# A hybrid transformer block with top-4 mixture of experts and gated embedding

A Trainium2 kernel in raw Bass, and a series of changes to it. Each change is traced through the code, then its result is given.

The kernel runs the mixing stage, top-4 routing, 32 experts in blocks of 64 token slots, and a gated embedding with a final norm on five concurrently running engine programs. The sync engine streams weights into the SBUF `arena`, whose bytes are reused from stage to stage; the tensor engine multiplies and transposes into PSUM, and the scalar and vector engines evacuate and post-process. The gpsimd engine gathers rows for each expert block and scatters the results with an accumulating DMA into `acc_rows`. In the last stage the sync engine loads `acc_rows` back into `hf` one 128-row tile at a time, along with `wg`, `gf_bc` and `pp`. Order between engines and DMAs comes from explicit counting semaphores, raised with `then_inc` or `sem_inc` and awaited with `wait_ge`.

## The inputs

The reference program's inputs, by name, type and shape:

~~~text
x: float32 [1, 512, 1024]
p: float32 [1, 1, 512, 256]
g_mix: float32 [1, 1024]
w_in: float32 [1, 1024, 4608]
w_out_a: float32 [1, 512, 1024]
w_out_b: float32 [1, 512, 1024]
w_out: float32 [1, 1024, 1024]
sgu_norm: float32 [1, 512]
sgu_w: float32 [1, 8, 128, 128]
sgu_b: float32 [1, 8, 128]
g_moe: float32 [1, 1024]
w_router: float32 [1, 1024, 32]
b_router: float32 [1, 32]
w1: float32 [1, 32, 1024, 2048]
b1: float32 [1, 32, 2048]
w2: float32 [1, 32, 1024, 1024]
b2: float32 [1, 32, 1024]
g_ple: float32 [1, 1024]
w_ple_gate: float32 [1, 1024, 1024]
w_ple_proj: float32 [1, 256, 1024]
g_final: float32 [1024]
~~~

## The kernel

This version passes the check below. Parts that the changes do not touch are left out, as marked.

~~~python
from contextlib import ExitStack
import concourse.bass as bass
from concourse import mybir
ALU = mybir.AluOpType
ACT = mybir.ActivationFunctionType
F32 = mybir.dt.float32
BF16 = mybir.dt.bfloat16
I32 = mybir.dt.int32
U32 = mybir.dt.uint32
AX_X = mybir.AxisListType.X
P = 128
EPS = 1e-6
SWIGLU_ALPHA = 1.702
SWIGLU_LIMIT = 7.0
TOP_K = 4
SLOTS = 64
SGU_CHUNK = 64
def hybrid_block(nc, x, p, g_mix, w_in, w_out_a, w_out_b, w_out, sgu_norm, sgu_w, sgu_b, g_moe, w_router,
                 b_router, w1, b1, w2, b2, g_ple, w_ple_gate, w_ple_proj, g_final, out, dbg=None):
    T, D = x.shape[1], x.shape[2]
    NT = T // P
    KD = D // P
    WIDTH = w_out_a.shape[1]
    KW = WIDTH // P
    HD = 64
    HP = WIDTH // (2 * HD)
    GROUPS = sgu_w.shape[1]
    E = w_router.shape[2]
    DE = w2.shape[2]
    PLE = p.shape[3]
    KP = PLE // P
    MAX_BLOCKS = (E * (SLOTS - 1) + T * TOP_K) // SLOTS
    NG = MAX_BLOCKS + 1
    ROWS = T + SLOTS
    CH = KD * WIDTH
    assert CH == 4096 and D == 1024 and DE == 1024 and NT == 4 and E == 32
    with ExitStack() as ctx:
        def sb(name, shape, dt=F32):
            return ctx.enter_context(nc.sbuf_tensor(name, shape, dt))
        def sem(name):
            return ctx.enter_context(nc.semaphore(name))
        c_rows = nc.dram_tensor("c_rows", (T, D), F32).ap()
        acc_rows = nc.dram_tensor("acc_rows", (ROWS, D), F32).ap()
        pp_rows = nc.dram_tensor("pp_rows", (T, D), F32).ap()
        acc_halves = acc_rows.rearrange("r (h n) -> (r h) n", h=2)
        arena = sb("arena", [P, 11 * CH])
        def chunk(i, lo=0, n=CH):
            return arena[:, i * CH + lo:i * CH + lo + n]
# ... lines 49 to 106 left out
        ATT = (NT + 3 + 2 + 1) * P
# ... lines 108 to 112 left out
        top_v = sb("top_v", [P, NT, 8])
        top_i = sb("top_i", [P, NT, 8], U32)
        top_f = sb("top_f", [P, NT, 8])
        onehot = xT[:, :, :].rearrange("p k s -> p (k s)").rearrange("p (t k e) -> p t k e", t=NT, k=TOP_K)
        mask = sb("mask", [P, NT, E])
        mask_b = sb("mask_b", [P, NT, E], BF16)
        gates = sb("gates", [P, NT, TOP_K])
        gsum = sb("gsum", [P, NT])
        grec = sb("grec", [P, NT])
        nmax = sb("nmax", [P, NT])
        n_blk = sb("n_blk", [P, 2, E])
        cum_f = sb("cum_f", [P, E + 1])
        heavy = sb("heavy", [P, 6, E])
        n_heavy = sb("n_heavy", [P, 8])
        base64 = sb("base64", [P, E])
        zeros_e = sb("zeros_e", [P, E])
        posm = sb("posm", [P, NT, E])
        pos = sb("pos", [P, NT * TOP_K])
        pos_i = sb("pos_i", [P, 3, NT * TOP_K], I32)
        pos_f = sb("pos_f", [P, 2, NT * TOP_K])
        tab_t = xT[:, 0:2, :]
        ps = ctx.enter_context(nc.psum_tensor("ps", [P, 8, 512], F32))
        s = {n: sem(n) for n in (
            "small_in", "g_bc_in", "wm_in", "bias_in", "x_again", "const_dve", "const_pool", "ident_ok",
            "sq_done", "rms_ok", "sqrt_done", "xn_ok", "xT_tr", "aT_act", "aT_dve", "wm_tr", "wmT_ok",
            "unit_done", "evac_act", "evac_dve", "z_done", "tri_done",
            "abs_ok", "ln_ok", "exp_ok", "sp_ok", "sp_masked", "w_ok", "w_masked",
            "ln_stats", "ln_std", "vs_ok", "ob_ok", "ob_tmp", "merged_ok", "oa_ok",
            "h_ok", "h_sq", "h_var", "h_std", "c_ok", "c_tr", "cT_ok", "logit_done", "c_written", "acc_done",
            "top_ok", "gexp_ok", "mask_ok", "rank_done", "route_ok", "table_done", "tables_ok",
            "dve_step", "act_step", "pool_step", "bias_ok",
            "tx_done", "xg_in", "xT_ok", "hA_done", "hB_done", "glu_ok", "sig_ok", "act_ok",
            "tA_done", "actT_ok", "mm2lo_done", "y_done", "y_ok", "y_free", "sel_ok", "moe_step", "tx_turn", "dma_turn",
            "p_in", "p_tr", "pT_ok", "pp_done", "pp_ok", "pp_written", "pp_in", "ple_in", "t_sq", "t_var", "t_std", "t_rec",
            "h_tr", "hT_act", "hT_dve",
            "pg_done", "pg_sig", "h2_ok", "f_sq", "f_var", "f_std", "out_ok", "out_written",
        )}
        PIECES = 12
        piece_in = [sem(f"piece_in_{j}") for j in range(4)]
        x_in = [sem(f"x_in_{t}") for t in range(NT)]
        ring_in = {c: sem(f"ring_in_{c}") for c in (2, 3, 6, 7)}
        GROUP_BUF = {"q": 2, "k": 3, "v": 6, "vs": 7, "u": 2, "ga0": 3, "ga1": 6, "gb0": 7, "gb1": 2,
                     "woa": 3, "wob": 2, "wo0": 7, "wo1": 6}
        LOAD_ORDER = ["q", "k", "v", "vs", "u", "ga0", "ga1", "gb0", "gb1", "woa", "wo1", "wo0", "wob"]
        COLS = {"q": 0, "k": 1, "v": 2, "u": 3, "vs": 4, "ga0": 5, "ga1": 6, "gb0": 7, "gb1": 8}
        fill = [(g, j) for g in ("vs", "u", "ga0", "ga1", "gb0", "gb1") for j in range(4)]
        units = [(g, j) for g in ("q", "k", "v") for j in range(4)]
        pe_plan = [("unit", u) for u in units]
        PER = len(fill) // HP // 2
        for hp in range(HP):
            pe_plan.append(("z", hp))
            pe_plan += [("unit", u) for u in fill[2 * PER * hp:2 * PER * hp + PER]]
            pe_plan.append(("tri", hp))
            pe_plan += [("unit", u) for u in fill[2 * PER * hp + PER:2 * PER * (hp + 1)]]
            pe_plan.append(("unit", ("out", hp)))
            if hp == 2:
                pe_plan += [("unit", ("sv", j)) for j in range(GROUPS // 2)]
            if hp == 0:
                pe_plan.append(("ln", 0))
        pe_plan += [("unit", ("woa", j)) for j in range(KD)] + [("unit", ("wob", j)) for j in range(KD)]
        units = [a for k, a in pe_plan if k == "unit"]
        MIX_UNITS = len(units)
        units += [("wo", j) for j in range(2 * NT)]
        ON_ACT = ("q", "v", "vs", "u", "ga0", "ga1", "gb0", "gb1", "out")
        evac_of, counts = {}, {"evac_act": 0, "evac_dve": 0}
        for u in units:
            e = "evac_act" if u[0] in ON_ACT else "evac_dve"
# ... lines 180 to 182 left out
        def unit_bank(u):
            return ps[:, 6 + (unit_no[u] - 1) % 2, :]
# ... lines 185 to 194 left out
        def tr_bank(t):
            return 6 * (t % 2)
        def logit_ps(t):
            return ps[:, 3 if t == NT - 1 else 2, t * E:(t + 1) * E]
        def ring_wait(eng, g):
            eng.wait_ge(ring_in[GROUP_BUF[g]], ring_count[g])
        OFF = {0: 0, 1: 512, 3: 896, 2: 1024}
        w_in_v = w_in[0].rearrange("(k p) n -> p k n", p=P)
        def ring_view(g, k=KD):
            return chunk(GROUP_BUF[g]).rearrange("p (k n) -> p k n", k=k)
# ... lines 205 to 212 left out
        wg = w1_buf[0][0]
        pp = chunk(8).rearrange("p (t n) -> p t n", t=NT)
        gf_bc = chunk(2, 0, 1024)
        hf = chunk(4).rearrange("p (t c) -> p t c", t=NT)
        hT = [chunk(5, 1024 * t, 1024).rearrange("p (k t) -> p k t", k=KD) for t in range(NT)]
        outs_sb = chunk(6).rearrange("p (t c) -> p t c", t=NT)
        sg = [chunk(7, 1024 * i, 1024) for i in range(2)]
        acc_in = [sem(f"acc_in_{t}") for t in range(NT)]
        block = ctx.enter_context(nc.Block())
        @block.sync
        def _(sp):
# ... lines 224 to 255 left out
                load_group(g)
            sp.wait_ge(s["unit_done"], unit_no[("out", HP - 1)])
            for t in range(NT):
                sp.dma_start(xs[:, t, :], x_v[:, t, :]).then_inc(s["x_again"], 16)
            load_group(LOAD_ORDER[-1])
            sp.wait_ge(s["ob_ok"], GROUPS // 2)
            sp.dma_start(wproj, w_ple_proj[0].rearrange("(k p) n -> p k n", p=P)).then_inc(s["p_in"], 16)
            sp.dma_start(p_sb, p[0, 0].rearrange("(t p) d -> p t d", p=P)).then_inc(s["p_in"], 16)
            def load_expert(pos_, e, par, first, w1a_free, w1b_free, w2lo_free, w2hi_free):
                free = {0: w1a_free, 4: w1b_free, 8: w2lo_free, 10: w2hi_free}
                for j in range(PIECES):
                    if j in free:
                        free[j]()
                    if j >= 3:
                        sp.wait_ge(piece_in[(j - 3) % 4], 16 * (3 * pos_ + (j - 3) // 4 + 1))
                    elif not first:
                        sp.wait_ge(piece_in[(j + 1) % 4], 16 * (3 * pos_))
                    if j < 8:
                        k = slice(2 * (j % 4), 2 * (j % 4) + 2)
                        dst, src = w1_buf[par][j // 4][:, k, :], w1_v[:, e, k, DE * (j // 4):DE * (j // 4 + 1)]
                    else:
                        k = 2 * (j % 2)
                        dst = (w2lo_buf[par] if j < 10 else w2hi_buf)[:, k:k + 2, :]
                        src = w2_v[:, e, 2 * (j - 8):2 * (j - 8) + 2, :]
                    sp.dma_start(dst, src).then_inc(piece_in[j % 4], 16)
            load_expert(0, 0, 0, True,
                        lambda: sp.wait_ge(s["merged_ok"], KD),
                        lambda: sp.wait_ge(s["unit_done"], unit_no[("wob", KD - 1)]),
                        lambda: sp.wait_ge(s["unit_done"], unit_no[("wob", KD - 1)]),
                        lambda: sp.wait_ge(s["pp_done"], NT))
            def h_left():
                sp.wait_ge(s["unit_done"], len(units))
                sp.wait_ge(s["acc_done"], 16 * (NT + 1))
                sp.wait_ge(s["xg_in"], 16)
                sp.wait_ge(s["c_ok"], NT)
            def pp_left():
                sp.wait_ge(s["pp_ok"], NT)
                sp.dma_start(pp_rows.rearrange("(t p) n -> p t n", p=P), pp_out).then_inc(s["pp_written"], 16)
                sp.wait_ge(s["pp_written"], 16)
            cum1 = [None]
            def first_done():
                cum1[0] = sp.value_load(cum_i[0:1, 1:2], min_val=1, max_val=MAX_BLOCKS)
                sp.wait_ge(s["y_done"], cum1[0])
            load_expert(1, 1, 1, False, h_left, pp_left,
                        lambda: sp.wait_ge(s["tables_ok"], 1), first_done)
            with sp.Fori(1, E // 2) as i:
                for par in range(2):
                    two_back = sp.value_load(cum_i[0:1, bass.ds(2 * i + par - 1, 1)], min_val=1, max_val=MAX_BLOCKS)
                    one_back = sp.value_load(cum_i[0:1, bass.ds(2 * i + par, 1)], min_val=1, max_val=MAX_BLOCKS)
                    expert = sp.value_load(perm_i[0:1, bass.ds(2 * i + par, 1)], min_val=0, max_val=E - 1)
                    load_expert(2 * i + par, expert, par, False,
                                lambda: sp.wait_ge(s["hA_done"], two_back),
                                lambda: sp.wait_ge(s["hB_done"], two_back),
                                lambda: sp.wait_ge(s["mm2lo_done"], two_back),
                                lambda: sp.wait_ge(s["y_done"], one_back))
            e30 = sp.value_load(cum_i[0:1, E - 1:E], min_val=1, max_val=MAX_BLOCKS)
            sp.wait_ge(s["hA_done"], e30)
            sp.dma_start(w1_buf[0][0], w_ple_gate[0].rearrange("(k p) n -> p k n", p=P)).then_inc(s["ple_in"], 16)
            sp.wait_ge(s["hB_done"], e30)
            sp.dma_start(gf_bc, g_final.rearrange("(a d) -> a d", a=1).to_broadcast([P, D])).then_inc(s["ple_in"], 16)
            nb = sp.value_load(cum_i[0:1, E:E + 1], min_val=1, max_val=MAX_BLOCKS)
            sp.wait_ge(s["acc_done"], 16 * (NT + 1) + nb * 16)
            for t in range(NT):
                sp.dma_start(hf[:, t, :], acc_rows[t * P:(t + 1) * P, :]).then_inc(acc_in[t], 16)
            sp.wait_ge(s["mm2lo_done"], e30)
            sp.dma_start(pp, pp_rows.rearrange("(t p) n -> p t n", p=P)).then_inc(s["pp_in"], 16)
            for t in range(NT):
                for n in range(2):
                    sl = slice(512 * n, 512 * n + 512)
                    sp.wait_ge(s["out_ok"], 2 * t + n + 1)
                    sp.dma_start(out_v[:, t, sl], outs_sb[:, t, sl]).then_inc(s["out_written"], 16)
            sp.wait_ge(s["out_written"], 32 * NT)
        @block.tensor
        def _(pe):
            def wait_unit_bank(u):
                n = unit_no[u]
                if n > 2:
                    e, c = evac_of[units[n - 3]]
                    pe.wait_ge(s[e], c)
            pe.wait_ge(s["ident_ok"], 1)
            for t in range(NT):
                pe.wait_ge(s["xn_ok"], t + 1)
                for k in range(KD):
                    last = pe.transpose(ps[:, k, t * P:(t + 1) * P], xs[:, t, k * P:(k + 1) * P], ident[:, :])
            last.then_inc(s["xT_tr"], 1)
            pe.wait_ge(s["aT_act"], KD // 2)
            pe.wait_ge(s["aT_dve"], KD // 2)
            pe.wait_ge(s["wm_in"], 16)
            for g in range(GROUPS):
                last = pe.transpose(ps[:, g // 4, (g % 4) * P:(g % 4 + 1) * P], wm_raw[:, g, :], ident[:, :])
            last.then_inc(s["wm_tr"], 1)
            def product_T(u, w, j, rhs, nk):
                for k in range(nk):
                    last = pe.matmul(unit_bank(u), w[:, k, j * P:(j + 1) * P], rhs[:, k, :],
                                     start=(k == 0), stop=(k == nk - 1))
                return last
            def unit(u):
                g, j = u
                wait_unit_bank(u)
# ... lines 355 to 436 left out
            def c_transposes(t):
                pe.wait_ge(s["c_ok"], t + 1)
                for k in range(KD):
                    last = pe.transpose(ps[:, k // 4, (k % 4) * P:(k % 4 + 1) * P], xs[:, t, k * P:(k + 1) * P],
                                        ident[:, :])
                last.then_inc(s["c_tr"], 1)
            def logits(t):
                pe.wait_ge(s["cT_ok"], t + 1)
                for k in range(KD):
                    last = pe.matmul(logit_ps(t), cT[:, k, :], w_router_sb[:, k, :],
                                     start=(k == 0), stop=(k == KD - 1))
                last.then_inc(s["logit_done"], 1)
# ... lines 449 to 461 left out
            c_transposes(3)
            pe.wait_ge(s["p_in"], 32)
            pe.wait_ge(s["h_ok"], 2 * NT)
            for k in range(KP):
                for t in range(NT):
                    last = pe.transpose(ps[:, 6 + k, t * P:(t + 1) * P], p_sb[:, t, k * P:(k + 1) * P], ident[:, :])
            last.then_inc(s["p_tr"], 1)
            logits(3)
            pe.wait_ge(s["mask_ok"], 2)
# ... lines 471 to 477 left out
            last.then_inc(s["rank_done"], 1)
            pe.wait_ge(s["pT_ok"], 1)
            for t in range(NT):
                if t > 1:
                    pe.wait_ge(s["pp_ok"], t - 1)
                for n in range(2):
                    for k in range(KP):
                        last = pe.matmul(ps[:, 4 + 2 * (t % 2) + n, :], pT[:, k, t * P:(t + 1) * P],
                                         wproj[:, k, n * 512:(n + 1) * 512], start=(k == 0), stop=(k == KP - 1))
                last.then_inc(s["pp_done"], 1)
            for j in range(NT * TOP_K):
                if j % TOP_K == 0:
# ... lines 490 to 493 left out
            def x_transposes():
                for k in range(KD):
                    last = pe.transpose(ps[:, 3, k * SLOTS:(k + 1) * SLOTS], xg[0:SLOTS, k * P:(k + 1) * P],
                                        ident[0:SLOTS, 0:SLOTS])
                last.then_inc(s["tx_done"], 1)
            def act_transposes(g, b):
                pe.wait_ge(s["act_ok"], 2 * g + b + 1)
                for c in range(2):
                    last = pe.transpose(ps[:, 4 + b, c * P:(c + 1) * P], glu[:, b, c * P:(c + 1) * P], ident[:, :])
                last.then_inc(s["tA_done"], 1)
            pe.wait_ge(s["xg_in"], 16)
            x_transposes()
            def experts_block(g, e, par):
# ... lines 507 to 521 left out
                act_transposes(g, 0)
                pe.wait_ge(s["xg_in"], 16 * g + 32)
                pe.sem_inc(s["tx_turn"], 1)
                x_transposes()
# ... lines 526 to 530 left out
                for b in range(2):
                    pe.wait_ge(s["actT_ok"], 2 * g + b + 1)
                    w2 = (w2lo_buf[par], w2hi_buf)[b]
                    for k in range(4):
# ... lines 535 to 538 left out
                        for half in range(2):
                            last = pe.matmul(ps[64 * half:64 * half + 64, 2, :],
                                             actT[:, b, k % 2, 64 * (k // 2):64 * (k // 2) + 64],
                                             w2[:, k, 512 * half:512 * half + 512],
                                             start=False, stop=(b == 1 and k == 3), skip_group_check=True)
                    last.then_inc(s["mm2lo_done" if b == 0 else "y_done"], 1)
            with pe.Fori(0, E // 2) as i:
                for par in range(2):
                    e = 2 * i + par
                    first = pe.value_load(cum_i[0:1, bass.ds(e, 1)], min_val=0, max_val=MAX_BLOCKS)
                    end = pe.value_load(cum_i[0:1, bass.ds(e + 1, 1)], min_val=1, max_val=MAX_BLOCKS)
                    with pe.Fori(first, end) as g:
                        experts_block(g, e, par)
            def h_transposes(t):
                pe.wait_ge(acc_in[t], 16)
                if t > 1:
                    pe.wait_ge(s["hT_act"], t - 1)
                    pe.wait_ge(s["hT_dve"], t - 1)
                for k in range(KD):
                    last = pe.transpose(ps[:, tr_bank(t) + k // 4, (k % 4) * P:(k % 4 + 1) * P],
                                        hf[:, t, k * P:(k + 1) * P], ident[:, :])
                last.then_inc(s["h_tr"], 1)
            def gate(t):
                pe.wait_ge(s["hT_act"], t + 1)
                pe.wait_ge(s["hT_dve"], t + 1)
                for n in range(2):
                    if t:
                        pe.wait_ge(s["pg_sig"], 2 * (t - 1) + n + 1)
                    for k in range(KD):
                        last = pe.matmul(ps[:, 2 + n, :], hT[t][:, k, :], wg[:, k, n * 512:(n + 1) * 512],
                                         start=(k == 0), stop=(k == KD - 1))
                    last.then_inc(s["pg_done"], 1)
            h_transposes(0)
            pe.wait_ge(s["ple_in"], 32)
            for t in range(NT):
                if t + 1 < NT:
                    h_transposes(t + 1)
                gate(t)
        @block.scalar
        def _(act):
            for t in range(NT):
                act.wait_ge(x_in[t], 16)
                act.activation(junk, xs[:, t, :], ACT.Square, accum_out=small[:, t:t + 1]).then_inc(s["sq_done"], 1)
                act.wait_ge(s["rms_ok"], t + 1)
                act.activation(small[:, 4 + t:5 + t], small[:, 4 + t:5 + t], ACT.Sqrt).then_inc(s["sqrt_done"], 1)
            act.wait_ge(s["small_in"], 16 * (5 + GROUPS))
            act.wait_ge(s["xT_tr"], 1)
            for k in range(0, KD, 2):
                act.activation(aT[:, k, :], ps[:, k, :], ACT.Copy, scale=g_mix_c[:, k:k + 1]).then_inc(s["aT_act"], 1)
            def evac(u):
                g, j = u
                act.wait_ge(s["unit_done"], unit_no[u])
                bank = unit_bank(u)
                if g == "q":
                    ins = act.activation(qT[:, j, :], bank, ACT.Copy, scale=float(HD) ** -0.5)
                elif g == "v":
                    ins = act.activation(v[:, j, :], bank, ACT.Copy)
                elif g == "out":
                    ins = act.activation(oaT[:, j, :], bank, ACT.Copy)
                elif g == "vs":
                    ins = act.activation(vs[:, j, :], bank, ACT.Gelu_apprx_tanh)
                elif g == "u":
                    ins = act.activation(uT[:, j, :], bank, ACT.Gelu_apprx_tanh)
                else:
                    if g == "gb0" and j == 0:
                        act.wait_ge(s["bias_ok"], 1)
                    dst = gateA if g[1] == "a" else gateB
# ... lines 606 to 630 left out
            def square_h(t):
                act.wait_ge(s["h_ok"], 2 * (t + 1))
                act.activation(ps[:, 4:6, :].rearrange("p b n -> p (b n)"), h[:, t, :], ACT.Square,
                               accum_out=small[:, 20 + t:21 + t]).then_inc(s["h_sq"], 1)
                act.wait_ge(s["h_var"], t + 1)
                act.activation(small[:, 28 + t:29 + t], small[:, 24 + t:25 + t], ACT.Sqrt).then_inc(s["h_std"], 1)
            def cT_copy(t):
                act.wait_ge(s["c_tr"], t + 1)
                act.activation(cT[:, :, :].rearrange("p k t -> p (k t)"), ps[:, 0:2, :].rearrange("p b n -> p (b n)"),
                               ACT.Copy).then_inc(s["cT_ok"], 1)
# ... lines 641 to 647 left out
            cT_copy(3)
            act.wait_ge(s["p_tr"], 1)
            act.activation(pT[:, :, :].rearrange("p k t -> p (k t)"), ps[:, 6:8, :].rearrange("p b n -> p (b n)"),
                           ACT.Copy).then_inc(s["pT_ok"], 1)
            for t in range(NT):
                if t in (0, NT - 1):
                    act.wait_ge(s["top_ok"], 1 + t // (NT - 1))
                last = act.activation(gates[:, t, :], top_v[:, t, 0:TOP_K], ACT.Exp, bias=nmax[:, t:t + 1],
                                      accum_out=gsum[:, t:t + 1])
            last.then_inc(s["gexp_ok"], 1)
            for t in range(NT):
                act.wait_ge(s["pp_done"], t + 1)
                act.activation(pp_out[:, t, :], ps[:, 4 + 2 * (t % 2):6 + 2 * (t % 2), :].rearrange("p b n -> p (b n)"),
                               ACT.Copy).then_inc(s["pp_ok"], 1)
            def x_copy():
                act.activation(xT[:, :, :].rearrange("p k s -> p (k s)"), ps[:, 3, :], ACT.Copy).then_inc(s["xT_ok"], 1)
            act.wait_ge(s["tx_done"], 1)
            x_copy()
            n_all = act.value_load(cum_i[0:1, E:E + 1], min_val=1, max_val=MAX_BLOCKS)
            with act.Fori(0, n_all) as g:
                for b in range(2):
                    act.wait_ge(s["glu_ok"], 2 * g + b + 1)
                    act.activation(sig[:, b, :], glu[:, b, :], ACT.Sigmoid, scale=SWIGLU_ALPHA).then_inc(s["sig_ok"], 1)
                for b in range(2):
                    act.wait_ge(s["tA_done"], 2 * g + b + 1)
                    act.activation(actT[:, b, :, :].rearrange("p c s -> p (c s)"), ps[:, 4 + b, 0:2 * P],
                                   ACT.Copy).then_inc(s["actT_ok"], 1)
                    if b == 0:
                        act.wait_ge(s["tx_done"], g + 2)
                        x_copy()
            def hT_copy(t):
                act.wait_ge(s["h_tr"], t + 1)
                for k in range(KD // 2):
                    last = act.activation(hT[t][:, k, :], ps[:, tr_bank(t), k * P:(k + 1) * P], ACT.Copy,
                                          scale=g_ple_c[:, k:k + 1])
                last.then_inc(s["hT_act"], 1)
            hT_copy(0)
            hT_copy(1)
            for t in range(NT):
                act.wait_ge(acc_in[t], 16)
                if t:
                    act.wait_ge(s["t_sq"], t)
                act.activation(ps[:, 4:6, :].rearrange("p b n -> p (b n)"), hf[:, t, :], ACT.Square,
                               accum_out=small[:, 32 + t:33 + t]).then_inc(s["t_sq"], 1)
            act.wait_ge(s["t_var"], 1)
            act.activation(small[:, 40:40 + NT], small[:, 36:36 + NT], ACT.Sqrt).then_inc(s["t_std"], 1)
            act.wait_ge(s["t_rec"], 1)
            for t in range(NT):
                for n in range(2):
                    act.wait_ge(s["pg_done"], 2 * t + n + 1)
                    act.activation(sg[t % 2][:, 512 * n:512 * n + 512], ps[:, 2 + n, :], ACT.Sigmoid,
                                   scale=small[:, 32 + t:33 + t]).then_inc(s["pg_sig"], 1)
                    if n == 0 and t + 2 < NT:
                        hT_copy(t + 2)
                if t == NT - 1:
                    act.activation(small[:, 56:57], small[:, 36:37], ACT.Sqrt)
                for n in range(2):
                    act.wait_ge(s["h2_ok"], 2 * t + n + 1)
                    act.activation(ps[:, 4 + n, :], hf[:, t, 512 * n:512 * n + 512], ACT.Square,
                                   accum_out=small[:, 44 + 2 * n:45 + 2 * n]).then_inc(s["f_sq"], 1)
                act.wait_ge(s["f_var"], t + 1)
                act.activation(small[:, 52 + t:53 + t], small[:, 48 + t:49 + t], ACT.Sqrt).then_inc(s["f_std"], 1)
        @block.vector
        def _(dve):
            done = [0]
            def link(ins):
                done[0] += 1
                ins.then_inc(s["dve_step"], 1)
                dve.wait_ge(s["dve_step"], done[0])
            link(dve.memset(zeros_e[:], 0.0))
            for t in range(NT):
                dve.wait_ge(s["sq_done"], t + 1)
                dve.tensor_scalar(small[:, 4 + t:5 + t], small[:, t:t + 1], 1.0 / D, EPS, ALU.mult,
# ... lines 721 to 756 left out
            def sigmoid(u):
                g, j = u
                e, c = evac_of[u]
                dve.wait_ge(s[e], c)
                gt = (gateA if g[1] == "a" else gateB)[:, 4 * int(g[2]) + j, :]
                link(dve.tensor_scalar(gt, gt, 1.0, None, ALU.add))
                link(dve.reciprocal(gt, gt))
# ... lines 764 to 912 left out
            STEPS = 10
            def experts_block(g):
                for b in range(2):
                    hh = ps[:, b, :].rearrange("p (n two) -> p n two", two=2)
                    dve.wait_ge(s["hA_done" if b == 0 else "hB_done"], g + 1)
                    dve.tensor_scalar(glu[:, b, :], hh[:, :, 0], SWIGLU_LIMIT, None, ALU.min).then_inc(s["glu_ok"], 1)
                    dve.tensor_scalar(lin[:, b, :], hh[:, :, 1], SWIGLU_LIMIT, -SWIGLU_LIMIT, ALU.min,
                                      ALU.max).then_inc(s["moe_step"], 1)
                    dve.wait_ge(s["sig_ok"], 2 * g + b + 1)
                    dve.tensor_tensor(glu[:, b, :], glu[:, b, :], sig[:, b, :], ALU.mult).then_inc(s["moe_step"], 1)
                    dve.wait_ge(s["moe_step"], 4 * g + 2 * b + 2)
                    dve.scalar_tensor_tensor(out=glu[:, b, :], in0=lin[:, b, :], scalar=1.0, in1=glu[:, b, :],
                                             op0=ALU.add, op1=ALU.mult).then_inc(s["act_ok"], 1)
                dve.wait_ge(s["y_done"], g + 1)
                dve.wait_ge(s["acc_done"], 16 * g + 16 * (NT + 1))
                dve.tensor_scalar(y_sb[:, :], ps[:, 2, :], gate_tab[:, bass.ds(g, 1)], None,
                                  ALU.mult).then_inc(s["y_ok"], 1)
            with dve.Fori(0, E // 2) as i:
                for par in range(2):
                    e = 2 * i + par
                    first = dve.value_load(cum_i[0:1, bass.ds(e, 1)], min_val=0, max_val=MAX_BLOCKS)
                    end = dve.value_load(cum_i[0:1, bass.ds(e + 1, 1)], min_val=1, max_val=MAX_BLOCKS)
                    nxt = dve.value_load(perm_i[0:1, bass.ds(e + 1, 1)], min_val=0, max_val=E - 1)
                    dve.tensor_copy(sel_cur[:, 1 - par, :],
                                    sel_sb[:, bass.ds(nxt, 1)].to_broadcast([96, SLOTS])).then_inc(s["sel_ok"], 1)
                    with dve.Fori(first, end) as g:
                        experts_block(g)
            def hT_copy(t):
                dve.wait_ge(s["h_tr"], t + 1)
                for k in range(KD // 2, KD):
                    last = dve.tensor_scalar(hT[t][:, k, :], ps[:, tr_bank(t) + 1, (k % 4) * P:(k % 4 + 1) * P],
                                             g_ple_c[:, k:k + 1], None, ALU.mult)
                last.then_inc(s["hT_dve"], 1)
            hT_copy(0)
            hT_copy(1)
            dve.wait_ge(s["t_sq"], NT)
            dve.tensor_scalar(small[:, 36:36 + NT], small[:, 32:32 + NT], 1.0 / D, EPS, ALU.mult,
                              ALU.add).then_inc(s["t_var"], 1)
            dve.wait_ge(s["t_std"], 1)
            dve.reciprocal(small[:, 32:32 + NT], small[:, 40:40 + NT]).then_inc(s["t_rec"], 1)
            for t in range(NT):
                if 2 <= t + 1 < NT:
                    hT_copy(t + 1)
                if t == 0:
                    dve.wait_ge(s["ple_in"], 32)
                    dve.wait_ge(s["pp_in"], 16)
                for n in range(2):
                    sl = slice(512 * n, 512 * n + 512)
                    dve.wait_ge(s["pg_sig"], 2 * t + n + 1)
                    link(dve.tensor_tensor(sg[t % 2][:, sl], sg[t % 2][:, sl], pp[:, t, sl], ALU.mult))
                    dve.tensor_tensor(hf[:, t, sl], hf[:, t, sl], sg[t % 2][:, sl], ALU.add).then_inc(s["h2_ok"], 1)
                dve.wait_ge(s["f_sq"], 2 * t + 2)
                link(dve.tensor_tensor(small[:, 48 + t:49 + t], small[:, 44:45], small[:, 46:47], ALU.add))
                dve.tensor_scalar(small[:, 48 + t:49 + t], small[:, 48 + t:49 + t], 1.0 / D, EPS, ALU.mult,
                                  ALU.add).then_inc(s["f_var"], 1)
                dve.wait_ge(s["f_std"], t + 1)
                link(dve.reciprocal(small[:, 63:64], small[:, 52 + t:53 + t]))
                for n in range(2):
                    sl = slice(512 * n, 512 * n + 512)
                    dve.scalar_tensor_tensor(out=outs_sb[:, t, sl], in0=hf[:, t, sl], scalar=small[:, 63:64],
                                             in1=gf_bc[:, sl], op0=ALU.mult, op1=ALU.mult).then_inc(s["out_ok"], 1)
        @block.gpsimd
        def _(pool):
            done = [0]
            def link(ins):
                done[0] += 1
                ins.then_inc(s["pool_step"], 1)
                pool.wait_ge(s["pool_step"], done[0])
            link(pool.memset(ident[:], 0.0))
            pool.affine_select(out=ident[:], in_=ident[:], pattern=[[-1, P]], compare_op=ALU.not_equal, fill=1.0,
                               base=0, channel_multiplier=1).then_inc(s["ident_ok"], 1)
            pool.memset(neg1[:], -1.0)
            pool.memset(tri[:], -1.0)
            pool.memset(ones_b[:], 1.0)
            pool.memset(upper_b[:], 1.0)
            link(pool.memset(sel_sb[:], 0.0))
            link(pool.affine_select(out=tri[:], in_=tri[:], pattern=[[-1, P]], compare_op=ALU.is_ge, fill=0.0,
                                    base=0, channel_multiplier=1))
            link(pool.affine_select(out=upper_b[:], in_=upper_b[:], pattern=[[1, P]], compare_op=ALU.is_gt, fill=0.0,
# ... lines 992 to 1014 left out
            def mask_diagonals(a):
                for t in range(NT):
                    d = a[:, OFF[t]:OFF[t] + P]
                    last = pool.affine_select(out=d, in_=d, pattern=[[1, P]], compare_op=ALU.is_gt, fill=0.0,
                                              base=0, channel_multiplier=-1)
                return last
# ... lines 1021 to 1032 left out
            def gather():
                pool.indirect_dma_start(out=xg[0:SLOTS, :], out_offset=None, in_=c_rows,
                                        in_offset=bass.IndirectOffsetOnAxis(ap=g_idx[:, 0:1], axis=0),
                                        ).then_inc(s["xg_in"], 16)
            pool.wait_ge(s["tables_ok"], 1)
            link(pool.tensor_copy(g_idx[:, :], tok_idx[0:SLOTS, 0:1]))
# ... lines 1039 to 1041 left out
            def gather_next(g, n):
                pool.wait_ge(s["tx_done"], g + 1)
                pool.tensor_copy(g_idx[:, :], tok_idx[0:SLOTS, bass.ds(g + 1, 1)]).then_inc(s["pool_step"], 1)
                pool.wait_ge(s["pool_step"], base + n)
                pool.sem_inc(s["dma_turn"], 1)
                gather()
            def scatter(g, n):
                pool.wait_ge(s["acc_done"], 16 * g + 16 * (NT + 1))
                pool.tensor_copy(s_idx[:, :], dst_idx[:, bass.ds(g, 1)]).then_inc(s["pool_step"], 1)
                pool.wait_ge(s["pool_step"], base + n)
                pool.wait_ge(s["y_ok"], g + 2)
                pool.sem_inc(s["dma_turn"], 1)
                pool.indirect_dma_start(out=acc_halves, out_offset=bass.IndirectOffsetOnAxis(ap=s_idx[:, 0:1], axis=0),
                                        in_=y_sb[:, :], in_offset=None, compute_op=ALU.add).then_inc(s["acc_done"], 16)
# ... lines 1056 to 1061 left out
_INS = ["x", "p", "g_mix", "w_in", "w_out_a", "w_out_b", "w_out", "sgu_norm", "sgu_w", "sgu_b", "g_moe", "w_router",
        "b_router", "w1", "b1", "w2", "b2", "g_ple", "w_ple_gate", "w_ple_proj", "g_final"]
def kernel(**inputs):
# ... lines 1065 to 1070 left out
    for name in _INS:
        a = _np.ascontiguousarray(inputs[name])
        arrays[f"in_{name}_dram"] = a
        args.append(nc.dram_tensor(f"in_{name}_dram", a.shape, _mybir.dt.from_np(a.dtype), kind="ExternalInput").ap())
    shape = inputs["x"].shape
    args.append(nc.dram_tensor("out_0_dram", shape, _mybir.dt.float32, kind="ExternalOutput").ap())
# ... lines 1077 to 1080 left out
~~~

## The check

Each version is built for the chip and then run in the instruction-level simulator with its race detector on. The run must end, and the outputs must be finite and agree with the reference within bounds. A version can fail by a data race (a PSUM bank conflict among them), a semaphore race, a deadlock, NaN or inf, wrong values, a read of memory that it has not written, or a refusal by the build. The simulator fills memory that was never written with NaN and refuses most reads of bytes that still belong to an earlier tile.

## Change 1, to the kernel above

This one passes the check and is taken as given; a later change starts from it.

~~~diff
--- before.py
+++ after.py
@@ -143,7 +143,7 @@
             "dve_step", "act_step", "pool_step", "bias_ok",
             "tx_done", "xg_in", "xT_ok", "hA_done", "hB_done", "glu_ok", "sig_ok", "act_ok",
             "tA_done", "actT_ok", "mm2lo_done", "y_done", "y_ok", "y_free", "sel_ok", "moe_step", "tx_turn", "dma_turn",
-            "p_in", "p_tr", "pT_ok", "pp_done", "pp_ok", "pp_written", "pp_in", "ple_in", "t_sq", "t_var", "t_std", "t_rec",
+            "p_in", "p_tr", "pT_ok", "pp_done", "pp_ok", "pp_written", "ple_in", "t_sq", "t_var", "t_std", "t_rec",
             "h_tr", "hT_act", "hT_dve",
             "pg_done", "pg_sig", "h2_ok", "f_sq", "f_var", "f_std", "out_ok", "out_written",
         )}
@@ -286,7 +286,6 @@
             def h_left():
                 sp.wait_ge(s["unit_done"], len(units))
                 sp.wait_ge(s["acc_done"], 16 * (NT + 1))
-                sp.wait_ge(s["xg_in"], 16)
                 sp.wait_ge(s["c_ok"], NT)
             def pp_left():
                 sp.wait_ge(s["pp_ok"], NT)
@@ -313,12 +312,12 @@
             sp.dma_start(w1_buf[0][0], w_ple_gate[0].rearrange("(k p) n -> p k n", p=P)).then_inc(s["ple_in"], 16)
             sp.wait_ge(s["hB_done"], e30)
             sp.dma_start(gf_bc, g_final.rearrange("(a d) -> a d", a=1).to_broadcast([P, D])).then_inc(s["ple_in"], 16)
+            sp.wait_ge(s["mm2lo_done"], e30)
+            sp.dma_start(pp, pp_rows.rearrange("(t p) n -> p t n", p=P)).then_inc(s["ple_in"], 16)
             nb = sp.value_load(cum_i[0:1, E:E + 1], min_val=1, max_val=MAX_BLOCKS)
             sp.wait_ge(s["acc_done"], 16 * (NT + 1) + nb * 16)
             for t in range(NT):
                 sp.dma_start(hf[:, t, :], acc_rows[t * P:(t + 1) * P, :]).then_inc(acc_in[t], 16)
-            sp.wait_ge(s["mm2lo_done"], e30)
-            sp.dma_start(pp, pp_rows.rearrange("(t p) n -> p t n", p=P)).then_inc(s["pp_in"], 16)
             for t in range(NT):
                 for n in range(2):
                     sl = slice(512 * n, 512 * n + 512)
@@ -954,8 +953,7 @@
                 if 2 <= t + 1 < NT:
                     hT_copy(t + 1)
                 if t == 0:
-                    dve.wait_ge(s["ple_in"], 32)
-                    dve.wait_ge(s["pp_in"], 16)
+                    dve.wait_ge(s["ple_in"], 48)
                 for n in range(2):
                     sl = slice(512 * n, 512 * n + 512)
                     dve.wait_ge(s["pg_sig"], 2 * t + n + 1)
~~~

## Change 2, on top of change 1

~~~diff
--- before.py
+++ after.py
@@ -568,7 +568,7 @@
                                          start=(k == 0), stop=(k == KD - 1))
                     last.then_inc(s["pg_done"], 1)
             h_transposes(0)
-            pe.wait_ge(s["ple_in"], 32)
+            pe.wait_ge(s["ple_in"], 48)
             for t in range(NT):
                 if t + 1 < NT:
                     h_transposes(t + 1)
~~~

The change raises the tensor engine's wait on ple_in before the gate matmuls from 32 to 48. Two things are to be checked: whether ple_in at 48 implies that the loads of w1_buf[0][0], gf_bc and pp have all landed, and whether all three loads can be issued and completed without needing anything the tensor engine does after that wait.

In the version it starts from, three sync-engine loads carry `.then_inc(s["ple_in"], 16)`: the one into `w1_buf[0][0]`, the one into `gf_bc` and the one into `pp`. The printed lines raise `ple_in` nowhere else, so it climbs to 3 × 16 = 48. The Trainium skill's page "DMA: Bandwidth & Descriptors" says that an engine's increment lands only after its data, and that only the full count means that all data landed. At 48 no increment of any of the three loads is missing, so `wg` is complete when `gate(0)` reads it, and so are `gf_bc` and `pp`.

The tensor engine reaches this wait only after `h_transposes(0)`, which begins with `pe.wait_ge(acc_in[t], 16)`. The load that raises `acc_in[0]` stands behind all three `ple_in` loads in the sync engine's program. Once that wait has passed, the sync engine has already left its waits on `hA_done`, `hB_done` and `mm2lo_done` and issued all three loads. A DMA in flight needs nothing from the tensor engine, so the count reaches 48 and the wait opens.

Verdict: it passes the check.

Result: the version passed the check.

## Change 3, to the kernel above

~~~diff
--- before.py
+++ after.py
@@ -684,7 +684,6 @@
             hT_copy(0)
             hT_copy(1)
             for t in range(NT):
-                act.wait_ge(acc_in[t], 16)
                 if t:
                     act.wait_ge(s["t_sq"], t)
                 act.activation(ps[:, 4:6, :].rearrange("p b n -> p (b n)"), hf[:, t, :], ACT.Square,
~~~

The change removes the scalar engine's wait on acc_in[t] before each Square of hf[:, t, :]. Two things are to be checked: whether the Squares for t of 2 and 3 are still ordered after the loads of those hf slices, and whether the h_tr waits in hT_copy(0) and hT_copy(1) order the Squares for t of 0 and 1 after their loads.

Each slice `hf[:, t, :]` is filled by its own sync-engine load, and load t raises only `acc_in[t]`. After the removal, the scalar engine has these waits between its expert loop and the Square for t of 2: `h_tr` at 1 and 2, in `hT_copy(0)` and `hT_copy(1)`, and `act.wait_ge(s["t_sq"], t)` at 1 and 2. `t_sq` is raised by the scalar engine's own Squares and tells nothing of a load. The tensor engine waits for `acc_in[2]` in `h_transposes(2)`, which raises `h_tr` to 3, but the scalar engine first asks for 3 in `hT_copy(2)`, behind all four Squares. The Squares for 2 and 3 are therefore unordered after their loads.

For t of 0 and 1, `h_transposes(t)` waits for `acc_in[t]` at 16 before its `last.then_inc(s["h_tr"], 1)`. `h_tr` at 2 thus covers both slices.

The first unprotected read is `hf[:, 2, :]`. Its Square can run while the load is still writing, and `small[:, 34:35]` then sums old bytes. This is a data race on that slice.

Verdict: it fails with a data race.

Result: the version failed with a data race.

~~~text
RaceCondition: Single-core race (core 0)
READ(arena) without proper synchronization with prior op WRITE(arena) that updates acc_in_2 to 16, but this READ only waited on acc_in_2 >= 0. The prior op is SDMA packets on HWDGE queue of SP (qSPDynamicHW) engines 0,1,2,3,4,5,6,7,8,9,10,11,12,13,14,15 (#433 on engine 0).
Prior Instruction I-470 :  SP DMACopy out=[dt.float32@arena_set+18432:[[45056, 128], [1, 1024]]] in=[dt.float32@acc_rows_set+262144:[[1024, 128], [1, 1024]]] queue=qSPDynamicHW mode=Copy oob_is_err=True cce_op=AluOpType.bypass single_packet=False ant_dge_precooked=True  update:S[acc_in_2]+=16
[cut]
~~~

## Change 4, on top of change 2

~~~diff
--- before.py
+++ after.py
@@ -944,7 +944,7 @@
                 last.then_inc(s["hT_dve"], 1)
             hT_copy(0)
             hT_copy(1)
-            dve.wait_ge(s["t_sq"], NT)
+            dve.wait_ge(s["t_sq"], 1)
             dve.tensor_scalar(small[:, 36:36 + NT], small[:, 32:32 + NT], 1.0 / D, EPS, ALU.mult,
                               ALU.add).then_inc(s["t_var"], 1)
             dve.wait_ge(s["t_std"], 1)
~~~

The change lowers the vector engine's wait on t_sq, before it computes small[:, 36:36 + NT], from NT to 1. Two things are to be checked: whether all four accum_out columns small[:, 32:36] are written before the tensor_scalar reads them, and whether the reciprocal's write to small[:, 32:36] is ordered after every Square's write to those columns.

The Square for t writes one column, `small[:, 32 + t:33 + t]`, and raises `t_sq` by one. The vector engine's next instruction reads `small[:, 32:32 + NT]`, which is columns 32 to 35, and a count of 1 vouches for column 32 only. The Square for t of 1 itself waits for `t_sq` at 1, so the event that releases the vector engine is the one that lets the second Square start. The vector engine is already waiting by then: after `h_tr` reaches 2 it has four 128-column copies to do, while the scalar engine has four such copies and a 1024-column Square. Columns 33 to 35 are still unwritten when the `tensor_scalar` reads them; the four Squares are their only printed earlier writers.

The reciprocal writes the same columns after `t_std`. The Sqrt that raises `t_std` stands behind all four Squares, and the Trainium skill's page "PSUM — Partial Sum Buffer" calls ScalarE's queue strict FIFO, so the Sqrt, and with it that overwrite, is queued behind them. The read of `small` comes earlier and meets memory that was never written.

Verdict: it reads memory that it has not written, or goes out of bounds.

Result: the version read memory that it had not written, or went out of bounds.

~~~text
RuntimeError: Attempt to read data for sbuf tensor small (id: 24) accessed memory that's partially uninitialized
~~~
